# A change to a kernel

A Trainium2 kernel in raw Bass. Each change is traced through the code before it is run; then its result is given, and at the end why.

## The inputs

From the reference program:

~~~python
D_MODEL = 1024
BATCH = 1
SEQ = 512
DEPTH = 2
CHUNK = 64
N_MIXERS = 2
FOX_HEADS = 8
FOX_HEAD_DIM = D_MODEL // FOX_HEADS
Q_BLOCK = 128
RET_HEADS = 4
RET_QK_DIM = D_MODEL // RET_HEADS
RET_V_DIM = 2 * D_MODEL // RET_HEADS
D_FF = -(-8 * D_MODEL // (3 * 256)) * 256
ROPE_BASE = 10000.0
EPS = 1e-6
N_FOX_LAYERS = (DEPTH + 1) // 2
N_RET_LAYERS = DEPTH // 2
N_NSA_LAYERS = (DEPTH + N_MIXERS - 1) // N_MIXERS
N_DIFF_LAYERS = DEPTH // N_MIXERS
REL_BUCKETS = 32
REL_MAX_DIST = 128
N_BIAS_MAPS = 16
NSA_HEADS = 16
NSA_GROUPS = 4
NSA_HPG = NSA_HEADS // NSA_GROUPS
NSA_HEAD_DIM = D_MODEL // NSA_HEADS
NSA_WIDTH = NSA_HEADS * NSA_HEAD_DIM
NSA_KV = NSA_GROUPS * NSA_HEAD_DIM
CMP_BLOCK = 32
CMP_STRIDE = 16
CMP_HIDDEN = 2 * NSA_HEAD_DIM
SEL_BLOCK = 64
SEL_TOPK = 8
WINDOW = 512
NSA_QBLOCK = 64
NSA_SPLIT_SIZES = [NSA_WIDTH] + [NSA_KV] * 6 + [3 * NSA_HEADS, NSA_WIDTH]
NSA_IN = sum(NSA_SPLIT_SIZES)
DIFF_HEADS = 8
DIFF_HALF = D_MODEL // (2 * DIFF_HEADS)
def setup_inputs(seed=0):
    out = dict(first_inputs(seed))
    for name, value in second_inputs(seed + 1).items():
        if name != "x":
            out[name + "_2"] = value
    return out
def setup_inputs(seed=0):
    import zlib
    import numpy as np
    out = dict(_drawn_inputs(seed))
    spreads = {}
    factors = {}
    for name, (base, spread) in spreads.items():
        noise = np.random.default_rng([zlib.crc32(name.encode()), seed]).standard_normal(out[name].shape)
        drawn = base * np.exp(spread * noise) if base else spread * noise
        out[name] = __import__('jax').numpy.asarray(drawn.astype(out[name].dtype))
    for name, factor in factors.items():
        out[name] = (out[name] * factor).astype(out[name].dtype)
    return out
~~~

## The kernel

This version passes the check below. Parts that the changes do not touch are left out, as marked.

~~~python
import math
from contextlib import ExitStack
import numpy as np
import concourse.bass as bass
from concourse import mybir
F32 = mybir.dt.float32
F32R = mybir.dt.float32r
ACT = mybir.ActivationFunctionType
ALU = mybir.AluOpType
AX = mybir.AxisListType
S = 512
D = 1024
# ... lines 13 to 18 left out
RAW_SLOTS, HL_SLOTS = 4, 5
# ... lines 20 to 52 left out
FFG = [(0, 256)] + [(256 + g * 512, 512) for g in range(5)]
SEVENS = (1, 2, 3, 4)
STEPS = (("X", "A11"), ("Y", "S2"), ("W", "S1"), ("X", "A12"), ("Y", "S3"), ("W", "S4"), ("Z", "A22"))
# ... lines 56 to 58 left out
QUADS = ("B11", "B12", "B22", "B21")
# ... lines 60 to 62 left out
UNIT = ("B11", "T1", "T2", "B21", "T3", "B22", "T4")
UNIT_AFTER = {0: (("T1", 0),), 1: (("T1", 1),), 3: (("T2", 0), ("T2", 1)), 4: (("T3", 0),), 5: (("T3", 1),), 6: (("T4", 0),), 7: (("T4", 1),)}
UNIT_STEPS = (("X", "A11"), ("Z", "S1"), ("Y", "S2"), ("X", "A12"), ("Y", "S3"), ("W", "S4"), ("Z", "A22"))
UNIT_BANKS = {"X": (0, 1), "Z": (2, 3), "Y": (4, 5), "W": (6, 7)}
PAIRED_BANKS = (0, 1, 4, 5), (2, 3, 6, 7)
UNIT_PARTS = {"C11": (0, 0), "C12": (0, 1), "C21": (1, 0), "C22": (1, 1)}
def weight_chunks():
    loads, chunks, turn = [], [], [0]
    def slot():
        turn[0] += 1
        return (turn[0] - 1) % RAW_SLOTS
# ... lines 74 to 85 stand in the diff
            for c in range(2):
                chunks.append((2, 512, where[c], form, (n, c)))
    def seven(name, r0, rows, halves):
        first, n = len(loads), len(chunks)
        where = {q: first + k for k, q in enumerate(QUADS)}
# ... lines 91 to 93 left out
        for form in SEVEN:
# ... lines 95 to 99 left out
    def ffn(i):
        def gate_up(g):
            c0, n = FFG[g]
            block8(f"ffi{i}", (c0, n))
            block8(f"ffi{i}", (FF + c0, n))
        def down(g):
            c0, n = FFG[g]
# ... lines 107 to 119 left out
    for b in (0, 2, 1, 3, 5):
        block8("fox", (b * 512, 512))
# ... lines 122 to 131 stand in the diff
                plain("reto", r0, 2, ((half * 512, 512),))
    ffn(1)
# ... lines 134 to 144 left out
        block8("diff", (b * 512, 512))
    block8("diffo", (0, 512))
# ... lines 147 to 152 stand in the diff
DIFF_STEPS = 33
TAIL_PARTS = range(16 * len(DIFF_FILL) - 3, 16 * len(DIFF_FILL))
POST_BANKS = [6, 7, 4, 5]
CMP_BANK = 2
# ... lines 157 to 165 left out
        self.bank = {}
# ... lines 167 to 171 left out
    def up(self, name, *keys, step=1):
        v = self.count.get(name, 0) + step
        self.count[name] = v
        for key in keys:
            self.value[name, key] = v
        self.newest[name.split("_")[0]] = (name, v)
        return self.sem(name), step
    def at(self, name, key):
        if self.counting:
            return self.sem(name), 0
        return self.sem(name), self.value[name, key]
# ... lines 183 to 194 left out
        self.do, self.met = engine, {}
        self.use = self.split = self.held = self.flip = 0
        self.free = {b: [] for b in range(8)}
        self.formed = None
        self.unit = [None, None]
        self.x = [None] * 4
    def wait_ge(self, sem, value):
        if value and self.met.get(id(sem), 0) < value:
            self.met[id(sem)] = value
            self.do.wait_ge(sem, value)
# ... lines 205 to 207 left out
def stage_begins(lane, T, before):
    for engine in ("pe", "act", "dve", "pool"):
        lane.wait_ge(*T.end(engine, before))
class Memory:
    pass
def memory(nc, ctx, I, C, out, scratch, kept):
    M = Memory()
    M.I, M.C, M.scratch = I, C, scratch
    M.kept = kept.rearrange("(t p) n -> p t n", p=128)
    M.x_rows = I["x"][0].rearrange("(t p) n -> p t n", p=128)
    M.out_rows = out[0].rearrange("(t p) n -> p t n", p=128)
    M.W = {
        "fox": I["fox_w_in"][0], "foxo": I["fox_w_out"][0], "ret": I["ret_w_in"][0], "reto": I["ret_w_out"][0],
        "ffi0": I["ffn_w_in"][0], "ffi1": I["ffn_w_in"][1], "ffo0": I["ffn_w_out"][0], "ffo1": I["ffn_w_out"][1],
        "nsa": I["nsa_w_in_2"][0], "nsao": I["nsa_w_out_2"][0], "diff": I["diff_w_in_2"][0], "diffo": I["diff_w_out_2"][0],
    }
    n = [0]
    def sb(stack, name, shape, dt=F32):
        n[0] += 1
        return stack.enter_context(nc.sbuf_tensor(f"{name}_{n[0]}", shape, dt))
    M.bank = [ctx.enter_context(nc.psum_tensor(f"bank{i}", [128, 512], F32)) for i in range(8)]
# ... lines 229 to 233 left out
    M.X = sb(ctx, "x", [128, 4, D])
    M.HTh, M.HTl = sb(ctx, "hTh", [128, 8, S], F32R), sb(ctx, "hTl", [128, 8, S], F32R)
    M.ident = sb(ctx, "ident", [128, 128])
    M.xn = [sb(ctx, "xn", [128, D]) for _ in range(2)]
    M.raw = [sb(ctx, "raw", [128, 1024])[:, :] for _ in range(RAW_SLOTS)]
    M.hl = [(sb(ctx, "wh", [128, 1024], F32R), sb(ctx, "wl", [128, 1024], F32R)) for _ in range(HL_SLOTS)]
    M.smalls = sb(ctx, "smalls", [128, CELLS, 4])
    M.spare = [M.xn[k // 2][:, k % 2 * S:k % 2 * S + S] for k in range(4)]
    def norm_rows(stack, junk=512):
        return sb(stack, "gain", [128, D]), sb(stack, "junk", [128, junk]), sb(stack, "cells", [128, 4, 8])
    M.norm = {}
    with ExitStack() as stack:
        M.norm["n0"] = norm_rows(stack)
        M.factors, M.minus_half, M.nought = sb(stack, "factors", [1, D]), sb(stack, "minus", [1, 128]), sb(stack, "nought", [128, S])
    with ExitStack() as stack:
        f = M.fox = Memory()
        f.qT, f.kT, f.V = sb(stack, "qT", [128, 8, S]), sb(stack, "kT", [128, 8, S]), sb(stack, "V", [128, 4, D])
# ... lines 251 to 263 left out
        f.kept, f.form = [sb(stack, "kept", [128, 2, S]) for _ in range(2)], sb(stack, "form", [128, 1024])
        return f
    with ExitStack() as stack:
        M.ffn = [ffn()]
# ... lines 268 to 271 left out
    with ExitStack() as stack:
        r = M.ret = Memory()
        r.V = sb(stack, "Vr", [128, 4, 2048])
        with ExitStack() as sub:
            r.tmp = [sb(sub, "tmp", [128, 2, S]) for _ in range(2)]
        r.s = forms | {"S4": (sb(stack, "rsh", [128, 4, 256], F32R), sb(stack, "rsl", [128, 4, 256], F32R))}
        r.bst, r.mv, r.cell = sb(stack, "bst", [128, 16, 6]), sb(stack, "mv", [128, 16, 2]), sb(stack, "vcell", [128, 5, 16])
        with ExitStack() as sub:
            r.qk = [sb(sub, "qr", [128, 8, S]), sb(sub, "kr", [128, 8, S])]
            pT0 = sb(sub, "pTr", [128, 4, S])
# ... lines 282 to 293 stand in the diff
        M.form = M.ffn[1].form
        M.gained = [x[:, k:k + 2, :].rearrange("p k c -> p (k c)") for x in (M.ffn[1].sg, M.ffn[1].pr) for k in (0, 2)]
# ... lines 296 to 321 left out
            M.Y = [sb(stack, "Y", [128, 4, D])]
# ... lines 323 to 325 left out
        d.qT, d.kT, d.V, d.Z = (sb(stack, "qd", [128, 8, S]), sb(stack, "kd", [128, 8, S]), sb(stack, "vd", [128, 4, D]),
                                sb(stack, "zd", [128, 8, S]))
# ... lines 328 to 337 left out
        M.Y.append(sb(stack, "Y", [128, 4, D]))
# ... lines 339 to 345 left out
def form_buffer(M, where, name):
# ... lines 347 to 353 stand in the diff
    nk, width, where, form, _ = CHUNKS[n]
    if form is None:
        return M.raw[LOADS[where][5]][:, 0:nk * width]
    if is_unit(n):
        return unit_buffer(M, n, SUMS[form][0] if form in SUMS else form)
    return form_buffer(M, where, SUMS[form][0] if form in SUMS else form)[:, 0:nk * width]
def chunk_loaded(T, n):
    _, _, where, form, first = CHUNKS[n]
    if form in SUMS:
# ... lines 363 to 389 left out
def load_chunk(lane, T, M, n):
    name, r0, nk, cols, _, slot = LOADS[n]
# ... lines 392 to 394 left out
    for c0, k in cols:
        src = M.W[name][r0:r0 + nk * 128, c0:c0 + k].rearrange("(t p) n -> p t n", p=128)
        lane.do.dma_start(view[:, :, a:a + k], src).then_inc(*T.up(f"raw{slot}", n, step=16))
        a += k
def sp_program(sp, T, M):
    at, up = T.at, T.up
    def load_x(t):
# ... lines 402 to 409 stand in the diff
            sp.wait_ge(*at("dve_lo", last))
            if CHUNKS[last][3] is not None:
                sp.wait_ge(*at("dve_form", (CHUNKS[last][4], "T3")))
        load_chunk(sp, T, M, n)
    sp.do.dma_start(M.X[:, 0, 0:512], M.x_rows[:, 0, 0:512]).then_inc(*up("xleft", "x", step=16))
    sp.do.dma_start(M.X[:, 0, 512:1024], M.x_rows[:, 0, 512:1024]).then_inc(*up("x0", "x", step=16))
    sp.do.dma_start(M.factors[:, :], M.I["norm_mix"][0:1, :]).then_inc(*up("ldn0", "row", step=16))
# ... lines 417 to 440 left out
    for half in range(2):
# ... lines 442 to 461 left out
    at, up, I = T.at, T.up, M.I
# ... lines 463 to 496 left out
    at, up, f = T.at, T.up, M.fox
# ... lines 498 to 512 left out
    at, up, b = T.at, T.up, M.bias
# ... lines 514 to 522 left out
def pool_ret(pool, T, M):
    at, up, r = T.at, T.up, M.ret
# ... lines 525 to 531 left out
    for half in range(2):
        for w in range(2):
            for f in (0, 2):
                n, tb = half * 4 + f, r.tmp[c % 2]
                pool.wait_ge(*at("dve_rope", (w, n + 1, "sin")))
                pool.do.tensor_tensor(r.qk[w][:, n, :], r.qk[w][:, n, :], tb[:, 1, :], ALU.subtract).then_inc(*up("pool_rope", (w, n)))
                pool.wait_ge(*at("dve_rope", (w, n + 1, "cos")))
                pool.do.tensor_tensor(r.qk[w][:, n + 1, :], r.qk[w][:, n + 1, :], tb[:, 0, :], ALU.add).then_inc(
                    *up("pool_rope", (w, n + 1), ("pair", c)))
                c += 1
        if half == 0:
# ... lines 543 to 549 stand in the diff
def quarter(x, k, s):
    return x[:, 4 * k:4 * k + 4, 256 * s:256 * s + 256]
def pool_forms(pool, T, M):
    at, up = T.at, T.up
    def step(form, n, a, b, op):
        pool.do.tensor_tensor(M.ret.sum[form], a, b, op).then_inc(*up("pool_s", (form, n)))
        pool.wait_ge(*at("pool_s", (form, n)))
    def h(k, s):
        return quarter(M.HTh, k, s).bitcast(F32)
    def l(k, s):
        return quarter(M.HTl, k, s).bitcast(F32)
    for k in range(0, 8, 4):
        for name, key in turned("n2")(k, None):
            pool.wait_ge(*at(name, key))
    s1, s2, s3, s4 = (M.ret.sum[f] for f in ("S1", "S2", "S3", "S4"))
    step("S1", 0, h(0, 1), h(1, 1), ALU.add)
    step("S1", 1, s1, l(0, 1), ALU.add)
    step("S1", 2, s1, l(1, 1), ALU.add)
# ... lines 568 to 581 stand in the diff
    k, s = {"A11": (0, 0), "A12": (1, 0), "A22": (1, 1), "S3": (0, 1)}[form]
    return quarter(M.HTh, k, s), quarter(M.HTl, k, s)
def pool_nsa(pool, T, M):
    at, up, a, I = T.at, T.up, M.nsa, M.I
# ... lines 586 to 591 left out
    pool.do.dma_start(M.kept, M.X[:, :, :]).then_inc(*up("stx", "kept", step=16))
    def load_bt(h):
        src = bass.AP(tensor=M.scratch.tensor, offset=M.scratch.offset + h * 1024 + 384, ap=[[1, 128], [1, 512]])
# ... lines 595 to 598 left out
    def load_w1(n):
        src = I[f"nsa_cmp_w1_{n}_2"][0].rearrange("(t p) n -> p t n", p=128)
# ... lines 601 to 658 left out
def pool_diff(pool, T, M):
    at, up, d, I = T.at, T.up, M.diff, M.I
# ... lines 661 to 665 left out
    def load_bt(h):
        for m in range(2):
            k = 2 * h + m
            src = bass.AP(tensor=M.scratch.tensor, offset=M.scratch.offset + k * 1024 + 384, ap=[[1, 128], [1, 512]])
# ... lines 670 to 689 left out
    for part, cells in enumerate(OCELLS):
# ... lines 691 to 698 left out
    for name, key in pe.free[b]:
# ... lines 700 to 703 left out
def pe_product(pe, T, M, tag, mode, rows, operand, ready, width, freed, late=None, ahead_of_last=None, banks=None):
# ... lines 705 to 745 left out
    T.bank[tag] = [b]
# ... lines 747 to 750 left out
        for name, key in ready(k, None):
# ... lines 752 to 756 left out
    pe.free[b] = freed(0)
def pe_by_tile(pe, T, M, tags, operand, ready, freed, late=None, closes=None, mode="T", turn_at=3):
# ... lines 759 to 799 left out
    for j, (where, form) in enumerate(STEPS):
# ... lines 801 to 820 left out
def pe_unit(pe, T, M, u, turn):
    at = T.at
    for j, (where, form) in enumerate(UNIT_STEPS):
        n = pe.use
        pe.use += 2
        h, l = ret_form(M, form)
        if form[0] == "S":
            pe.wait_ge(*at("act_rs", form))
            pe.wait_ge(*at("dve_rs", form))
# ... lines 830 to 840 stand in the diff
                pe_bank(pe, T, b)
            elif where in ("X", "Z"):
                pe.wait_ge(*at("act_seed", (u, "Y" if where == "X" else "Z", r)))
            else:
                pe.wait_ge(*at("act_seed", (u, "Y" if j == 2 else "W", r)))
            for c in range(2):
                wh, wl, nk = chunk_views(M, n + c)
                pe_weights(pe, T, n + c)
                for k in range(nk):
                    x, y = h[:, c * nk + k, cols], l[:, c * nk + k, cols]
                    for q, (a, w) in enumerate([(x, wh), (x, wl), (y, wh)]):
                        end = c == 1 and k == nk - 1 and q == 2
                        i = pe.do.matmul(M.bank[b][:, :], a, w[:, k, :], start=j < 2 and c == 0 and k == 0 and q == 0, stop=end,
                                         skip_group_check=True)
                if r == 1 or c == 1:
                    i.then_inc(*T.up("pe_product", *[("ret unit", u, j, r)] * c, *[("chunk", n + c)] * r))
def seven_form(f, g, form):
    a, b = f.ah[g % 2], f.al[g % 2]
    if form in f.s:
# ... lines 860 to 874 left out
    for half in range(2):
# ... lines 876 to 906 left out
    for half in range(2):
# ... lines 908 to 914 left out
        pe.free[bi] = [("act_ht", (norm, t, half)), ("dve_ht", (norm, t, half))]
def dve_frees(name, tag):
    return lambda o: [(name, (tag, o))]
def pe_busy(pe, T, M, times):
    pe.wait_ge(*T.at("dve_half", "nought"))
    for _ in range(times):
# ... lines 921 to 927 left out
        pe.free[b] = [("act_gain", c)]
# ... lines 929 to 941 left out
    at, up, f, h_ = T.at, T.up, M.fox, halves(M)
    ready = turned("n0")
# ... lines 944 to 963 left out
        pe.free[b] = [("dve_max", ("fox", n))]
# ... lines 965 to 971 left out
        pe.free[b] = [("act_pt", ("fox", n))]
# ... lines 973 to 1006 left out
def pe_ffn(pe, T, M, i, late, closes):
    at, up, f, ready, h_ = T.at, T.up, M.ffn[i], turned(late[0]), halves(M)
# ... lines 1009 to 1046 left out
def pe_ret(pe, T, M):
    at, up, r, h_ = T.at, T.up, M.ret, halves(M)
    ready = turned("n2")
    pe.flip ^= 1
    pe_by_tile(pe, T, M, ["ret v0"], h_, ready, lambda tag, o: [("act_out", (tag, o))], late=("n2", {2: (3,)}),
               turn_at=2)
    for half in range(2):
# ... lines 1054 to 1061 stand in the diff
            pe_bank(pe, T, j)
            for w in range(2):
# ... lines 1064 to 1068 left out
            i.then_inc(*up("pe_score", ("ret", h, j)))
            pe.free[j] = [("dve_decay", (h, j))]
    scores(0)
    for h in range(4):
        if h < 3:
            scores(h + 1)
# ... lines 1075 to 1081 stand in the diff
                                 start=j == 0, stop=j == i)
            t.then_inc(*up("pe_pv", ("ret", h, i)))
            pe.free[b] = [("act_y", (h, i))]
    T.note("pe", "ret attention")
    def turn(g):
        banks = T.bank["ret turn", g] = PAIRED_BANKS[g == 2]
        for t in range(4):
            b = banks[t]
            pe_bank(pe, T, b)
            pe.wait_ge(*at("dve_gated", (g, t)))
# ... lines 1092 to 1094 left out
            i.then_inc(*up("pe_turned", ("ret", g, t)))
            pe.free[b] = [("act_ht", ("ret", g, t)), ("dve_ht", ("ret", g, t))]
    def out_group(g):
# ... lines 1098 to 1103 left out
        if g == 3:
            pe_by_tile(pe, T, M, tags, operand, y_ready, lambda tag, o: [("dve_x", (tag, o))], closes=("n3", {1: (0,), 2: (1,), 3: (2,)}))
# ... lines 1106 to 1112 stand in the diff
    out_group(0)
    turn(1)
# ... lines 1115 to 1120 left out
def pe_nsa(pe, T, M):
    at, up, a, h_ = T.at, T.up, M.nsa, halves(M)
    ready = turned("n4")
# ... lines 1124 to 1132 left out
    pe.free[b] = [("dve_pe", 1)]
# ... lines 1134 to 1146 left out
        pe.free[b] = [("act_hid", w)]
# ... lines 1148 to 1157 left out
    pe.free[b] = [("dve_gate", "copy")]
# ... lines 1159 to 1164 left out
    pe.free[b] = [("act_kcmp", "hi"), ("dve_kcmp", "lo")]
# ... lines 1166 to 1171 left out
    pe.free[b] = [("dve_vcmp", "values")]
    pe.flip = 1
# ... lines 1174 to 1185 left out
        pe.free[CMP_BANK] = [("dve_cmp", (2 * t + par, 3, "max")) for par in range(2)]
# ... lines 1187 to 1196 left out
        qs, pe.free[b] = slice(i * 128, i * 128 + 128), [("dve_max", ("nsa", n))]
# ... lines 1198 to 1213 left out
        pe.free[b] = [("dve_pt" if nsa_dve(n) else "act_pt", ("nsa", n))]
# ... lines 1215 to 1267 left out
    at, up, d, h_ = T.at, T.up, M.diff, halves(M)
    ready = turned("n5")
# ... lines 1270 to 1276 left out
    pe.free[b] = [("dve_sub", "subln")]
# ... lines 1278 to 1286 left out
        T.bank[tag] = [6, 7, 6, 7]
# ... lines 1288 to 1325 left out
        pe.free[b] = [("act_pt", ("diff", n))]
# ... lines 1327 to 1348 left out
        pe.free[b] = [("dve_pr", k)]
# ... lines 1350 to 1397 left out
    pe.flip = 0
# ... lines 1399 to 1402 left out
def act_split(act, T, M):
    n = act.split
    if n == len(CHUNKS):
        return
    act.split += 1
    src = chunk_source(M, n)
    act.wait_ge(*chunk_loaded(T, n))
    if n >= HL_SLOTS:
        act.wait_ge(*T.at("pe_product", ("chunk", n - HL_SLOTS)))
    nk, width = CHUNKS[n][0:2]
    if width in BESIDE:
        act.wait_ge(*T.at("pool_blank", "beside"))
        act.do.activation(chunk_views(M, n)[0], src.rearrange("p (t n) -> p t n", t=nk), ACT.Copy).then_inc(*T.up("act_hi", n))
        return
    act.do.activation(M.hl[n % HL_SLOTS][0][:, 0:src.shape[1]], src, ACT.Copy).then_inc(*T.up("act_hi", n))
# ... lines 1418 to 1421 left out
def act_product(act, T, M, chunks, n_out=0, take=None):
    for c in range(chunks):
        if c == chunks - 1:
            for o in range(n_out):
                take(o)
        act_split(act, T, M)
def act_by_tile(act, T, M, take=None, late=None):
# ... lines 1429 to 1441 left out
    _, junk, cells = M.norm[norm]
# ... lines 1443 to 1450 left out
    for half in range(2):
# ... lines 1452 to 1456 left out
        for half in range(2):
# ... lines 1458 to 1495 left out
    at, up, f = T.at, T.up, M.fox
    act_by_tile(act, T, M, late=("n0", {1: (2,), 2: (3,)}))
# ... lines 1498 to 1502 left out
        act.do.activation(u, u, ACT.Exp, scale=-1.0).then_inc(*up("act_f", "exp"))
        act.wait_ge(*at("act_f", "exp"))
        act.do.activation(u, u, ACT.Ln, bias=1.0).then_inc(*up("act_f", "ln"))
# ... lines 1506 to 1523 left out
        act.do.activation(buf, buf, ACT.Exp, bias=mx, scale=-1.0, accum_out=sm).then_inc(*up("act_exp", ("fox", n)))
# ... lines 1525 to 1556 left out
    at, up, f = T.at, T.up, M.ffn[i]
# ... lines 1558 to 1574 left out
    def high(g, form):
        act.wait_ge(*at("dve_sum", (i, g, form)))
        act.do.activation(seven_form(f, g, form)[0], seven_sum(f, form), ACT.Copy).then_inc(*up("act_s", (i, g, form)))
# ... lines 1578 to 1608 left out
        for _ in range(3):
# ... lines 1610 to 1656 left out
        for half in range(2):
# ... lines 1658 to 1673 left out
def act_ret(act, T, M):
    at, up, r = T.at, T.up, M.ret
    def take_v(h):
        def take(o):
            if h == 0:
                stage_begins(act, T, "ffn0")
            act.wait_ge(*at("pe_product", (f"ret v{h}", o)))
            act.do.activation(r.V[:, o, h * 512:h * 512 + 512], M.bank[T.bank[f"ret v{h}"][o]][:, :], ACT.Copy).then_inc(
                *up("act_out", (f"ret v{h}", o)))
        return take
# ... lines 1684 to 1690 stand in the diff
            act.wait_ge(*at("stx", "ret"))
        act.do.activation(ret_form(M, form)[0], M.ret.sum[form], ACT.Copy).then_inc(*up("act_rs", form))
    act_by_tile(act, T, M, take_v(0), late=("n2", {2: (3,)}))
    act_product(act, T, M, 4)
    act_product(act, T, M, 4)
    act_product(act, T, M, 4, 4, take_v(1))
    act_split(act, T, M)
    high("S1")
    act_split(act, T, M)
# ... lines 1700 to 1711 stand in the diff
        for i in (3, 2, 1, 0):
# ... lines 1713 to 1716 left out
            act.wait_ge(*at("pe_pv", ("ret", h, i)))
# ... lines 1718 to 1754 stand in the diff
            act.wait_ge(*at("pe_turned", ("ret", g, t)))
# ... lines 1756 to 1767 stand in the diff
                    seed(u, "Y", "X", 0, i)
                if j == 1:
                    keep(u, i)
                if j == 2:
                    seed(u, "W", "Y", 2, i)
                if j == 3:
                    silu(u, "C11", i)
                if j == 4:
# ... lines 1776 to 1786 stand in the diff
            act_product(act, T, M, 2)
# ... lines 1788 to 1798 left out
def act_nsa(act, T, M):
    at, up, a = T.at, T.up, M.nsa
    bank = T.bank
    act_by_tile(act, T, M)
    def take_c(o):
        stage_begins(act, T, "ffn1")
        act.wait_ge(*at("pe_product", ("nsa c", o)))
        for g2 in range(2):
            g, src = 2 * (o % 2) + g2, M.bank[bank["nsa c"][o]][64 * g2:64 * g2 + 64, :]
# ... lines 1808 to 1827 left out
    def hidden(w):
        act.wait_ge(*at("pe_cmp", ("hidden", w)))
        act.wait_ge(*at("dve_pev", w))
        src = M.bank[bank["nsa hidden", w]][:, 0:128].rearrange("p (g c) -> p g c", g=4)[:, :, 0:31]
# ... lines 1832 to 1913 left out
def act_diff(act, T, M):
# ... lines 1915 to 1963 left out
    def silu(k):
        for o in (k, k + 1):
            act.wait_ge(*at("act_z", (f"diff z{o // 4 * 4}", o % 4)))
        act.do.activation(d.Z[:, k:k + 2, :], d.Z[:, k:k + 2, :], ACT.Silu).then_inc(*up("act_silu", ("diff z", k), ("diff z", k + 1)))
    def high(k):
        act.wait_ge(*at("dve_pr", k))
        act.do.activation(M.HTh[:, k, :], d.pr[k], ACT.Copy).then_inc(*up("act_ht", ("diff o", k)))
# ... lines 1971 to 2009 left out
def dve_split(dve, T, M):
    n = dve.split
    if n == len(CHUNKS):
        return
    dve.split += 1
    src = chunk_source(M, n)
    m = src.shape[1]
    wh, wl = M.hl[n % HL_SLOTS]
    dve.wait_ge(*T.at("act_hi", n))
    nk, width = CHUNKS[n][0:2]
    if width in BESIDE:
        h, l, _ = chunk_views(M, n)
        dve.do.tensor_tensor(l, src.rearrange("p (t n) -> p t n", t=nk), h.bitcast(F32), ALU.subtract).then_inc(*T.up("dve_lo", n))
        return
    dve.do.tensor_tensor(wl[:, 0:m], src, wh[:, 0:m].bitcast(F32), ALU.subtract).then_inc(*T.up("dve_lo", n))
    if is_unit(n):
        base = CHUNKS[n][4][0]
        for form, c in UNIT_AFTER.get(n - base, ()):
            dve_unit_sum(dve, T, M, base + c, n, form)
        return
    for form in AFTER.get(CHUNKS[n][3], ()):
        dve_sum(dve, T, M, n, form)
def dve_unit_sum(dve, T, M, n, done, form):
    where, key = CHUNKS[n][2], CHUNKS[n][4]
    x, y = {"T1": ("B12", "B11"), "T2": ("B22", "T1"), "T3": ("B22", "B12"), "T4": ("B21", "T2")}[form]
    for q in (x, y):
        if q in where:
            dve.wait_ge(*T.at(f"raw{LOADS[where[q]][5]}", where[q]))
    dve.wait_ge(*T.at("dve_lo", done))
# ... lines 2039 to 2045 stand in the diff
        dve.unit[key[1]] = key[0] + 2 * UNIT.index("T2") + key[1]
    buffer = {"T1": "B11", "T2": "form"}
    out, a, b = (unit_buffer(M, n, buffer.get(q, q)) for q in ({"T1": "B11", "T2": "form", "T3": "B12", "T4": "B21"}[form], x, y))
    dve.do.tensor_tensor(out, a, b, ALU.subtract).then_inc(*T.up("dve_form", (key, form)))
def dve_sum(dve, T, M, n, form):
    nk, width, where, own, first = CHUNKS[n]
    x, y = SUMS[form][1:3]
    for q in (x, y):
        if q in where:
            dve.wait_ge(*T.at(f"raw{LOADS[where[q]][5]}", where[q]))
    dve.wait_ge(*T.at("dve_lo", n))
# ... lines 2057 to 2069 left out
def dve_product(dve, T, M, chunks, n_out=0, take=None):
    for c in range(chunks):
        if c == chunks - 1:
            for o in range(n_out):
                take(o)
        dve_split(dve, T, M)
# ... lines 2076 to 2134 left out
def dve_add_and_scale(dve, T, M, norm, tag, half):
    add = dve_add(dve, T, M, tag, half)
# ... lines 2137 to 2180 left out
    def take_v(half):
        def take(o):
            stage_begins(dve, T, "n0")
            dve.wait_ge(*at("pe_product", (f"fox v{half}", o)))
            dve.do.tensor_copy(f.V[:, o, half * 512:half * 512 + 512], M.bank[T.bank[f"fox v{half}"][o]][:, :]).then_inc(
                *up("dve_out", (f"fox v{half}", o)))
        return take
# ... lines 2188 to 2320 left out
    def low(g, form):
        h, l = seven_form(f, g, form)
        dve.wait_ge(*at("act_s", (i, g, form)))
        dve.do.tensor_tensor(l, seven_sum(f, form), h.bitcast(F32), ALU.subtract).then_inc(*up("dve_s", (i, g, form)))
# ... lines 2325 to 2501 left out
def dve_ret(dve, T, M):
    at, up, r = T.at, T.up, M.ret
    cos, sin = r.cs[:, 0, :], r.cs[:, 1, :]
    def take_rope(half, w):
        def take(o):
            n, tag = half * 4 + o, f"ret qk{half}{w}"
            c = 4 * half + 2 * w + o // 2
            ps, tb = M.bank[T.bank[tag][o]][:, :], r.tmp[c % 2]
            stage_begins(dve, T, "ffn0")
            dve.wait_ge(*at("pe_product", (tag, o)))
            dve.wait_ge(*at("ldcs", "turns"))
            if o % 2 == 0:
                dve.do.tensor_tensor(r.qk[w][:, n, :], ps, cos, ALU.mult).then_inc(*up("dve_rope", (w, n, "cos")))
                if c >= 2:
                    dve.wait_ge(*at("pool_rope", ("pair", c - 2)))
                dve.do.tensor_tensor(tb[:, 0, :], ps, sin, ALU.mult).then_inc(*up("dve_rope", (w, n, "sin")))
            else:
                dve.do.tensor_tensor(tb[:, 1, :], ps, sin, ALU.mult).then_inc(*up("dve_rope", (w, n, "sin")))
                dve.do.tensor_tensor(r.qk[w][:, n, :], ps, cos, ALU.mult).then_inc(*up("dve_rope", (w, n, "cos")))
        return take
    dve_by_tile(dve, T, M, late=("n2", {2: (3,)}))
    def low(form):
        h, l = ret_form(M, form)
        dve.wait_ge(*at("act_rs", form))
        dve.do.tensor_tensor(l, M.ret.sum[form], h.bitcast(F32), ALU.subtract).then_inc(*up("dve_rs", form))
    for w in range(2):
        dve_product(dve, T, M, 4, 4, take_rope(0, w))
    dve_product(dve, T, M, 4)
    dve_split(dve, T, M)
    low("S1")
# ... lines 2532 to 2546 stand in the diff
            if h >= 2:
                dve.wait_ge(*at("pe_pv", ("ret", h - 2, 0)))
            elif h == 1:
                for t in (2, 3):
                    dve.wait_ge(*at("pe_turned", ("n2", t, 1)))
            n = 512 - 128 * j
            dve.do.tensor_tensor(r.pT[h % 2][j][:, j * 128:], M.bank[j][:, 0:n], r.DT[:, h, 0:n], ALU.mult).then_inc(*up("dve_decay", (h, j)))
    def normalise(h, i):
# ... lines 2555 to 2562 left out
        dve.do.tensor_scalar(v, var, 1.0, EPS, ALU.mult, ALU.add).then_inc(*up("dve_ycell", (h, i, "v")))
# ... lines 2564 to 2569 left out
        dve.wait_ge(*at("dve_ycell", (key, "half")))
        dve.do.scalar_tensor_tensor(out=o, in0=a, scalar=1.5, in1=y, op0=ALU.add, op1=ALU.mult).then_inc(*up("dve_ycell", (key, "o")))
# ... lines 2572 to 2578 stand in the diff
        if h == 2:
            dve_split(dve, T, M)
# ... lines 2581 to 2600 stand in the diff
        ks = slice(g % 2 * 4, g % 2 * 4 + 4)
        for t in range(4):
            ts = slice(t * 128, t * 128 + 128)
            pv = M.bank[T.bank["ret turn", g][t]][:, :].rearrange("p (k c) -> p k c", k=4)
# ... lines 2605 to 2620 stand in the diff
                if j == 5:
                    join(u, "C12", i)
# ... lines 2623 to 2634 stand in the diff
        if g < 2:
# ... lines 2636 to 2642 left out
def dve_nsa(dve, T, M):
    at, up, a, bank = T.at, T.up, M.nsa, T.bank
    def take_v(o):
        stage_begins(dve, T, "ffn1")
        dve.wait_ge(*at("pe_product", ("nsa v", o)))
        dve.do.tensor_copy(a.V[:, o, :], M.bank[bank["nsa v"][o]][:, :]).then_inc(*up("dve_out", ("nsa v", o)))
    def take_c(o):
        dve.wait_ge(*at("act_kvc", o))
        for g2 in range(2):
            g, src = 2 * (o % 2) + g2, M.bank[bank["nsa c"][o]][64 * g2:64 * g2 + 64, :]
# ... lines 2653 to 2680 left out
    for w in range(2):
        src = by_step(M.bank[bank["nsa positions"]][0:64, w * 32:w * 32 + 32])
# ... lines 2683 to 2720 left out
    def largest(n):
# ... lines 2722 to 2729 left out
        c0 = 32 if beside(n) else 0
# ... lines 2731 to 2797 left out
    def take_v(tag, o):
        half = int(tag[-1])
        stage_begins(dve, T, "nsa")
        dve.wait_ge(*at("pe_product", (tag, o)))
        dve.do.tensor_copy(d.V[:, o, half * 512:half * 512 + 512], M.bank[bank[tag][o]][:, :]).then_inc(*up("dve_out", (tag, o)))
# ... lines 2803 to 2857 left out
    def join(n):
        L = 128 * (n % 4 + 1)
        b0, b1, r1 = d.rows[n % 6][:, 0:L], d.seconds[n % 3][:, 0:L], M.smalls[:, (2 * n + 1) % CELLS, 2:3]
        dve.wait_ge(*at("pool_weigh", ("diff", n, 1)))
        if n % 4 == 3:
            dve.wait_ge(*at("dve_weigh", ("diff", n)))
        dve.do.scalar_tensor_tensor(out=b0, in0=b1, scalar=r1, in1=b0, op0=ALU.mult, op1=ALU.add).then_inc(*up("dve_join", n))
# ... lines 2865 to 2889 left out
    def gated(k):
        dve.wait_ge(*at("pe_turned", ("diff o", k)))
        dve.wait_ge(*at("dve_sub", "subln"))
        dve.wait_ge(*at("act_silu", ("diff z", k)))
        dve.do.scalar_tensor_tensor(out=d.pr[k], in0=M.bank[k % 4][:, :], scalar=d.subl[:, k:k + 1], in1=d.Z[:, k, :], op0=ALU.mult,
                                    op1=ALU.mult).then_inc(*up("dve_pr", k))
    def low(k):
        dve.wait_ge(*at("act_ht", ("diff o", k)))
        dve.do.tensor_tensor(M.HTl[:, k, :], d.pr[k], M.HTh[:, k, :].bitcast(F32), ALU.subtract).then_inc(*up("dve_ht", ("diff o", k)))
# ... lines 2899 to 2956 left out
def kernel(**inputs):
# ... lines 2958 to 2961 left out
    for name in NAMES:
        a = np.ascontiguousarray(inputs[name])
        arrays[f"in_{name}"] = a
        I[name] = nc.dram_tensor(f"in_{name}", a.shape, mybir.dt.from_np(a.dtype), kind="ExternalInput").ap()
# ... lines 2966 to 2969 left out
    scratch = nc.dram_tensor("bias_by_lag", [16, 1024], F32, kind="Internal").ap()
# ... lines 2971 to 2974 left out
~~~

## The check

Each version is built for the chip and then run in the instruction-level simulator with its race detector on. The run must end, and the outputs must be finite and agree with the reference within bounds. A version can fail by a data race, a semaphore race, a deadlock, NaN or inf, wrong values, a read of memory that it has not written, or a refusal by the build. The simulator fills memory that was never written with NaN and refuses most reads of bytes that still belong to an earlier tile.

## Change 1, to the kernel above

~~~diff
--- before.py
+++ after.py
@@ -74,12 +74,12 @@
     def plain(name, r0, nk, cols):
         chunks.append((nk, sum(n for _, n in cols), len(loads), None, None))
         loads.append((name, r0, nk, cols, len(chunks) - 1, slot()))
-    def unit(name, c0):
+    def unit(name, c0, more):
         n, where = len(chunks), ({}, {})
         for q in QUADS:
             for c in range(2):
                 where[c][q] = len(loads)
-                at = slot() if q[1] == "1" else RAW_SLOTS + (c if q == "B22" else 2 + c)
+                at = slot() if q[1] == "1" else more + (c if q == "B22" else 2 + c)
                 loads.append((name, 512 * (int(q[1]) - 1) + 256 * c, 2, ((c0 + 512 * (int(q[2]) - 1), 512),),
                               n + 2 * UNIT.index(HELD[q]) + c, at))
         for form in UNIT:
@@ -122,10 +122,10 @@
     block8("foxo", (0, 512))
     block8("foxo", (512, 512))
     ffn(0)
-    for b in (4, 0, 2, 5, 1, 3, 6, 7):
+    for b in (4, 0, 2, 5, 1, 3):
         block8("ret", (b * 512, 512))
-    for b in (8, 10):
-        unit("ret", b * 512)
+    for b in (6, 8, 10):
+        unit("ret", b * 512, RAW_SLOTS if b > 6 else RAW_SLOTS + 4)
     for g in range(4):
         for half in range(2):
             for r0 in range(g * 512, g * 512 + 512, 256):
@@ -147,6 +147,7 @@
     block8("diffo", (512, 512))
     return loads, chunks
 LOADS, CHUNKS = weight_chunks()
+UNITS = sorted({chunk[4][0] for chunk in CHUNKS if isinstance(chunk[4], tuple)})
 BEFORE = [max((m for m in range(n) if LOADS[m][5] == load[5]), default=None) for n, load in enumerate(LOADS)]
 LOWER_READ = ("chunk", next(n for name, r0, _, cols, n, _ in LOADS if (name, r0, cols[0][0]) == ("nsa", 256, 3120)))
 DIFF_FILL = [("diff q4", "F"), ("diff k4", "F"), ("diff v1", "T"), ("diff z0", "F"), ("diff z4", "F")]
@@ -282,12 +283,15 @@
             r.pT = [[pT0[:, j, :] for j in range(4)], M.spare]
             r.sum = {form: x.rearrange("p (k s) -> p k s", k=4) for form, x in (
                 ("S1", pT0[:, 0:2, :].rearrange("p j c -> p (j c)")), ("S2", pT0[:, 2:4, :].rearrange("p j c -> p (j c)")),
-                ("S3", M.xn[1][:, :]), ("S4", pT0[:, 0:2, :].rearrange("p j c -> p (j c)")))}
+                ("S3", pT0[:, 0:2, :].rearrange("p j c -> p (j c)")), ("S4", pT0[:, 2:4, :].rearrange("p j c -> p (j c)")))}
             r.DT, r.cs = sb(sub, "DT", [128, 4, S]), sb(sub, "cs", [128, 2, S])
         M.raw += [sb(stack, "more", [128, 1024])[:, :] for _ in range(4)]
-        r.form = [sb(stack, "rform", [128, 1024]) for _ in range(2)]
+        M.raw += [r.V[:, 2, 1024:2048], r.V[:, 3, 1024:2048], M.xn[0][:, :], M.xn[1][:, :]]
+        gate_forms = [sb(stack, "rform", [128, 1024])[:, :] for _ in range(2)]
+        r.form = [[r.V[:, c, 1024:2048] for c in range(2)], gate_forms, gate_forms]
         r.gs1 = {"C12": M.spare[0:2], "C22": M.spare[2:4]}
-        r.gs, r.p5 = sb(stack, "gs", [128, 8, S]), sb(stack, "p5", [128, 2, S])
+        r.gs, gate_p5 = sb(stack, "gs", [128, 8, S]), sb(stack, "p5", [128, 2, S])
+        r.p5 = [pT0[:, 0:2, :], gate_p5[:, :, :], gate_p5[:, :, :]]
         M.norm["n3"] = norm_rows(stack)
     with ExitStack() as stack:
         M.ffn.append(ffn())
@@ -347,7 +351,7 @@
     return M.form[:, :] if name == "form" else M.raw[LOADS[where[name]][5]]
 def unit_buffer(M, n, name):
     where, c = CHUNKS[n][2], CHUNKS[n][4][1]
-    return M.ret.form[c][:, :] if name == "form" else M.raw[LOADS[where[name]][5]]
+    return M.ret.form[UNITS.index(CHUNKS[n][4][0])][c] if name == "form" else M.raw[LOADS[where[name]][5]]
 def is_unit(n):
     return isinstance(CHUNKS[n][4], tuple)
 def chunk_source(M, n):
@@ -402,8 +406,13 @@
         sp.do.dma_start(M.X[:, t, :], M.x_rows[:, t, :]).then_inc(*up(f"x{t}", "x", step=16))
     def load_weights(n):
         slot = LOADS[n][5]
-        if BEFORE[n] is None and slot >= RAW_SLOTS:
+        if BEFORE[n] is None and RAW_SLOTS <= slot < RAW_SLOTS + 4:
             sp.wait_ge(*at("pe_score", ("ret", 3, 3)))
+        if BEFORE[n] is None and slot >= RAW_SLOTS + 4:
+            stage_begins(sp, T, "ffn0")
+            for t in (2, 3):
+                for half in range(2):
+                    sp.wait_ge(*at("pe_turned", ("n2", t, half)))
         if BEFORE[n] is not None:
             last = LOADS[BEFORE[n]][4]
             sp.wait_ge(*at("act_hi", last))
@@ -543,7 +552,7 @@
             pool_forms(pool, T, M)
     T.note("pool", "ret attention")
     T.note("pool", "ret gates")
-    pool.wait_ge(*at("pe_product", ("ret unit", 1, 2, 1)))
+    pool.wait_ge(*at("pe_product", ("ret unit", 2, 2, 1)))
     for t in range(4):
         pool.do.dma_start(M.X[:, t, :], M.kept[:, t, :]).then_inc(*up(f"ldx{t}", ("back", "ret"), step=16))
     T.note("pool", "ret")
@@ -568,14 +577,12 @@
     step("S2", 0, s1, h(0, 0), ALU.subtract)
     step("S2", 2, s2, l(0, 0), ALU.subtract)
     pool.wait_ge(*at("dve_rs", "S1"))
-    step("S4", 0, h(1, 0), s2, ALU.subtract)
-    step("S4", 2, s4, l(1, 0), ALU.add)
-    for t in (2, 3):
-        for half in range(2):
-            pool.wait_ge(*at("pe_turned", ("n2", t, half)))
     step("S3", 0, h(0, 0), h(0, 1), ALU.subtract)
     step("S3", 1, s3, l(0, 0), ALU.add)
     step("S3", 2, s3, l(0, 1), ALU.subtract)
+    pool.wait_ge(*at("dve_rs", "S2"))
+    step("S4", 0, h(1, 0), s2, ALU.subtract)
+    step("S4", 2, s4, l(1, 0), ALU.add)
 def ret_form(M, form):
     if form in M.ret.s:
         return [x[:, :, :] for x in M.ret.s[form]]
@@ -830,11 +837,11 @@
         for r in range(2):
             if j == 6 and r == 1:
                 for i in range(2):
-                    pe.free[UNIT_BANKS["X"][i]] = [("act_silu", ("ret g", u, "C11", i))]
+                    pe.free[UNIT_BANKS["X"][i]] = [("act_unit", (u, "C11", i))]
                     pe.free[UNIT_BANKS["Y"][i]] = [("act_seed", (u, "Z", i)), ("dve_unit", (u, "C22", i))]
                     pe.free[UNIT_BANKS["W"][i]] = [("dve_unit", (u, "C12", i))]
-                    pe.free[UNIT_BANKS["Z"][i]] = [("act_silu", ("ret g", u, "C21", i))]
-                if u == 1:
+                    pe.free[UNIT_BANKS["Z"][i]] = [("act_unit", (u, "C21", i))]
+                if u == 2:
                     turn()
             b, cols = UNIT_BANKS[where][r], slice(r * 128, r * 128 + 128)
             if j < 2:
@@ -1054,8 +1061,11 @@
         for w in range(2):
             pe_product(pe, T, M, f"ret qk{half}{w}", "F", 8, h_, ready, 512,
                        lambda o: [("dve_rope", (w, half * 4 + o, "sin")), ("dve_rope", (w, half * 4 + o, "cos"))])
-        pe_product(pe, T, M, f"ret v{1 + half}", "T", 8, h_, ready, 512, dve_frees("act_out", f"ret v{1 + half}"))
-    pe_product(pe, T, M, "ret v3", "T", 8, h_, ready, 512, dve_frees("act_out", "ret v3"))
+        if half == 0:
+            pe_product(pe, T, M, "ret v1", "T", 8, h_, ready, 512, dve_frees("act_out", "ret v1"))
+            pe.flip ^= 1
+    assert T.bank["ret qk11"] == [4, 5, 6, 7]
+    pe_unit(pe, T, M, 0, None)
     def scores(h):
         for j in range(4):
             n = 512 - 128 * j
@@ -1075,7 +1085,10 @@
         for i in (3, 2, 1, 0):
             b = 4 + i
             pe_bank(pe, T, b)
-            pe.wait_ge(*at("act_out", (f"ret v{h}", 3)))
+            if h < 2:
+                pe.wait_ge(*at("act_out", (f"ret v{h}", 3)))
+            else:
+                pe.wait_ge(*(at("act_unit", (0, "C21", 1)) if h == 2 else at("dve_unit", (0, "C12", 1))))
             for j in range(i + 1):
                 pe.wait_ge(*at("dve_decay", (h, j)))
                 t = pe.do.matmul(M.bank[b][:, :], r.pT[h % 2][j][:, i * 128:i * 128 + 128], r.V[:, j, h * 512:h * 512 + 512],
@@ -1106,7 +1119,7 @@
             return
         for half, tag in enumerate(tags):
             pe_product(pe, T, M, tag, "T", 4, operand, y_ready, 512, dve_frees("dve_x", tag), banks=PAIRED_BANKS[half ^ (g == 2)])
-    for u in range(2):
+    for u in (1, 2):
         pe_unit(pe, T, M, u, lambda: turn(0))
     pe.flip = 0
     T.note("pe", "ret gates")
@@ -1684,7 +1697,7 @@
     def high(form):
         act.wait_ge(*at("pool_s", (form, 2)))
         if form == "S3":
-            act.wait_ge(*at("pe_product", ("ret v3", 3)))
+            act.wait_ge(*at("pe_product", ("ret qk11", 3)))
         elif form == "S4":
             act.wait_ge(*at("pool_rope", ("pair", 7)))
         else:
@@ -1700,12 +1713,58 @@
     high("S2")
     act_product(act, T, M, 2)
     act_product(act, T, M, 4)
-    act_product(act, T, M, 4, 4, take_v(2))
-    high("S4")
-    act_product(act, T, M, 2)
-    for o in range(4):
-        take_v(3)(o)
+    def gs(u, q, i):
+        return r.gs1[q][i] if u == 1 and q in r.gs1 else r.gs[:, 4 * UNIT_PARTS[q][0] + 2 * UNIT_PARTS[q][1] + i, :]
+    def bank(where, i):
+        return M.bank[UNIT_BANKS[where][i]][:, :]
+    def seed(u, to, of, j, i):
+        act.wait_ge(*at("pe_product", ("ret unit", u, j, i)))
+        if to == "Z":
+            act.wait_ge(*at("act_seed", (u, "p5", i)))
+        elif u == 0:
+            for part in ("sin", "cos"):
+                act.wait_ge(*at("dve_rope", (1, UNIT_BANKS[to][i], part)))
+        elif u == 1:
+            act.wait_ge(*at("act_y", (3, UNIT_BANKS[to][i] - 4)))
+        else:
+            act.wait_ge(*at("dve_unit", (u - 1, "C22" if to == "Y" else "C12", i)))
+        if to == "Y" and u == 2:
+            act.wait_ge(*at("act_seed", (u - 1, "Z", i)))
+        act.do.activation(bank(to, i), bank(of, i), ACT.Copy).then_inc(*up("act_seed", (u, to, i)))
+    def keep(u, i):
+        act.wait_ge(*at("pe_product", ("ret unit", u, 1, i)))
+        if u == 0:
+            act.wait_ge(*at("dve_rs", "S3"))
+        if u == 2:
+            act.wait_ge(*at("dve_unit", (u - 1, "C12", i)))
+            act.wait_ge(*at("dve_unit", (u - 1, "C22", i)))
+        act.do.activation(r.p5[u][:, i, :], bank("Z", i), ACT.Copy).then_inc(*up("act_seed", (u, "p5", i)))
+    def values(q, i):
+        t = 2 * UNIT_PARTS[q][0] + i
+        act.wait_ge(*at("pe_product", ("ret unit", 0, 3 if q == "C11" else 6, i)))
+        for c in range(2):
+            act.wait_ge(*at("dve_form", (CHUNKS[UNITS[0] + c][4], "T4")))
+            act.wait_ge(*at("dve_lo", UNITS[0] + 2 * UNIT.index("B22") + c))
+        act.do.activation(r.V[:, t, 1024:1536], bank("X" if q == "C11" else "Z", i), ACT.Copy).then_inc(*up("act_unit", (0, q, i)))
     high("S3")
+    for j in range(7):
+        for i in range(2):
+            if j == 0:
+                seed(0, "Y", "X", 0, i)
+            if j == 1:
+                keep(0, i)
+            if j == 2:
+                seed(0, "W", "Y", 2, i)
+            if j == 3:
+                values("C11", i)
+            if j == 4:
+                seed(0, "Z", "Y", 4, i)
+            if j < 6:
+                act_split(act, T, M)
+        if j == 2:
+            high("S4")
+    for i in range(2):
+        values("C21", i)
     for h in range(4):
         if h == 2:
             act_split(act, T, M)
@@ -1718,37 +1777,16 @@
             act.do.activation(r.V[:, i, h * 512:h * 512 + 512], M.bank[4 + i][:, :], ACT.Identity, bias=r.cell[:, 4, m:m + 1],
                               scale=r.cell[:, 3, m:m + 1]).then_inc(*up("act_y", (h, i)))
     T.note("act", "ret attention")
-    def gs(u, q, i):
-        return r.gs1[q][i] if u == 0 and q in r.gs1 else r.gs[:, 4 * UNIT_PARTS[q][0] + 2 * UNIT_PARTS[q][1] + i, :]
-    def bank(where, i):
-        return M.bank[UNIT_BANKS[where][i]][:, :]
-    def seed(u, to, of, j, i):
-        act.wait_ge(*at("pe_product", ("ret unit", u, j, i)))
-        if to == "Z":
-            act.wait_ge(*at("act_seed", (u, "p5", i)))
-        elif u == 0:
-            act.wait_ge(*at("act_y", (3, UNIT_BANKS[to][i] - 4)))
-        else:
-            act.wait_ge(*at("dve_unit", (u - 1, "C22" if to == "Y" else "C12", i)))
-        if to == "Y" and u:
-            act.wait_ge(*at("act_seed", (u - 1, "Z", i)))
-        act.do.activation(bank(to, i), bank(of, i), ACT.Copy).then_inc(*up("act_seed", (u, to, i)))
-    def keep(u, i):
-        act.wait_ge(*at("pe_product", ("ret unit", u, 1, i)))
-        if u:
-            act.wait_ge(*at("dve_unit", (u - 1, "C12", i)))
-            act.wait_ge(*at("dve_unit", (u - 1, "C22", i)))
-        act.do.activation(r.p5[:, i, :], bank("Z", i), ACT.Copy).then_inc(*up("act_seed", (u, "p5", i)))
     def silu(u, q, i):
         if q in ("C11", "C21"):
             act.wait_ge(*at("pe_product", ("ret unit", u, 3 if q == "C11" else 6, i)))
-            if u:
-                act.wait_ge(*at("dve_gated", (2 * (u - 1) + UNIT_PARTS[q][1], 2 * UNIT_PARTS[q][0] + i)))
+            if u == 2:
+                act.wait_ge(*at("dve_gated", (UNIT_PARTS[q][1], 2 * UNIT_PARTS[q][0] + i)))
             src = bank("X" if q == "C11" else "Z", i)
         else:
             act.wait_ge(*at("dve_unit", (u, q, i)))
             src = gs(u, q, i)
-        act.do.activation(gs(u, q, i), src, ACT.Silu).then_inc(*up("act_silu", ("ret g", u, q, i)))
+        act.do.activation(gs(u, q, i), src, ACT.Silu).then_inc(*up("act_unit", (u, q, i)))
     def turn(g):
         ks = slice(g % 2 * 4, g % 2 * 4 + 4)
         for t in range(4):
@@ -1756,12 +1794,12 @@
             act.do.activation(M.HTh[:, ks, t * 128:t * 128 + 128], M.bank[T.bank["ret turn", g][t]][:, :].rearrange("p (k c) -> p k c", k=4),
                               ACT.Copy).then_inc(*up("act_ht", ("ret", g, t)))
     act_split(act, T, M)
-    for u in range(2):
+    for u in (1, 2):
         for j in range(7):
             if j == 6:
                 for i in range(2):
                     silu(u, "C12", i)
-                if u:
+                if u == 2:
                     turn(0)
             for i in range(2):
                 if j == 0:
@@ -1776,11 +1814,11 @@
                     seed(u, "Z", "Y", 4, i)
                 if j == 5:
                     silu(u, "C22", i)
-                if j == 6 and u == 0:
+                if j == 6 and u == 1:
                     silu(u, "C21", i)
                 act_split(act, T, M)
     for i in range(2):
-        silu(1, "C21", i)
+        silu(2, "C21", i)
     T.note("act", "ret gates")
     for g in range(3):
         for _ in range(2):
@@ -2039,7 +2077,10 @@
     if form != "T1":
         dve.wait_ge(*T.at("dve_form", (key, {"T2": "T1", "T3": "T2", "T4": "T2"}[form])))
     if form == "T2":
-        dve.wait_ge(*T.at("pe_score", ("ret", 3, 3)))
+        if key[0] > UNITS[0] + 1:
+            dve.wait_ge(*T.at("pe_score", ("ret", 3, 3)))
+        else:
+            stage_begins(dve, T, "ffn0")
         if dve.unit[key[1]] is not None:
             dve.wait_ge(*T.at("dve_lo", dve.unit[key[1]]))
             dve.wait_ge(*T.at("dve_form", (CHUNKS[dve.unit[key[1]]][4], "T4")))
@@ -2532,15 +2573,41 @@
     dve_split(dve, T, M)
     low("S2")
     dve_product(dve, T, M, 2, 4, take_rope(1, 0))
-    dve_product(dve, T, M, 4, 4, take_rope(1, 1))
     dve_product(dve, T, M, 4)
-    low("S4")
-    dve_product(dve, T, M, 2)
+    for o in range(4):
+        take_rope(1, 1)(o)
+    def gs(u, q, i):
+        if u == 0:
+            return r.V[:, 2 * UNIT_PARTS[q][0] + i, 1536:2048]
+        return r.gs1[q][i] if u == 1 and q in r.gs1 else r.gs[:, 4 * UNIT_PARTS[q][0] + 2 * UNIT_PARTS[q][1] + i, :]
+    def join(u, q, i):
+        dve.wait_ge(*at("act_seed", (u, "Z", i)) if q == "C22" else at("pe_product", ("ret unit", u, 5, i)))
+        dve.wait_ge(*at("act_seed", (u, "p5", i)))
+        if u == 0:
+            for c in range(2):
+                dve.wait_ge(*at("dve_form", (CHUNKS[UNITS[0] + c][4], "T4")))
+        if u == 1:
+            dve.wait_ge(*at("pe_pv", ("ret", 3, 0)))
+        dve.do.tensor_tensor(gs(u, q, i), r.p5[u][:, i, :], M.bank[UNIT_BANKS["Y" if q == "C22" else "W"][i]][:, :], ALU.add).then_inc(
+            *up("dve_unit", (u, q, i)))
+    for j in range(7):
+        if j < 6:
+            dve_split(dve, T, M)
+        if j == 0:
+            low("S3")
+        if j < 6:
+            dve_split(dve, T, M)
+        if j == 2:
+            low("S4")
+        for i in range(2):
+            if j == 4:
+                join(0, "C22", i)
+            if j == 5:
+                join(0, "C12", i)
     def decay(h):
         if h == 0:
             dve.wait_ge(*at("dve_rs", "S4"))
-        elif h == 1:
-            dve.wait_ge(*at("dve_rs", "S3"))
+            dve.wait_ge(*at("dve_unit", (0, "C12", 1)))
         for j in range(4):
             dve.wait_ge(*at("pe_score", ("ret", h, j)))
             dve.wait_ge(*at("lddt", "decay"))
@@ -2572,7 +2639,6 @@
         dve.wait_ge(*at("dve_ycell", (key, "o")))
         dve.do.scalar_tensor_tensor(out=nm, in0=mean, scalar=-1.0, in1=o, op0=ALU.mult, op1=ALU.mult).then_inc(*up("dve_ycell", (h, i, "shift")))
     decay(0)
-    low("S3")
     for h in range(4):
         if h < 3:
             decay(h + 1)
@@ -2581,20 +2647,11 @@
         for i in (3, 2, 1, 0):
             normalise(h, i)
     T.note("dve", "ret attention")
-    def gs(u, q, i):
-        return r.gs1[q][i] if u == 0 and q in r.gs1 else r.gs[:, 4 * UNIT_PARTS[q][0] + 2 * UNIT_PARTS[q][1] + i, :]
-    def join(u, q, i):
-        dve.wait_ge(*at("act_seed", (u, "Z", i)) if q == "C22" else at("pe_product", ("ret unit", u, 5, i)))
-        dve.wait_ge(*at("act_seed", (u, "p5", i)))
-        if u == 0:
-            dve.wait_ge(*at("pe_pv", ("ret", 3, 0)))
-        dve.do.tensor_tensor(gs(u, q, i), r.p5[:, i, :], M.bank[UNIT_BANKS["Y" if q == "C22" else "W"][i]][:, :], ALU.add).then_inc(
-            *up("dve_unit", (u, q, i)))
     def gated(u, q):
         for i in range(2):
-            h, o = 2 * u + UNIT_PARTS[q][1], 2 * UNIT_PARTS[q][0] + i
+            h, o = 2 * (u - 1) + UNIT_PARTS[q][1], 2 * UNIT_PARTS[q][0] + i
             ys = r.V[:, o, h * 512:h * 512 + 512]
-            dve.wait_ge(*at("act_silu", ("ret g", u, q, i)))
+            dve.wait_ge(*at("act_unit", (u, q, i)))
             dve.wait_ge(*at("act_y", (h, o)))
             dve.do.tensor_tensor(ys, ys, gs(u, q, i), ALU.mult).then_inc(*up("dve_gated", (h, o)))
     def turn(g):
@@ -2605,16 +2662,16 @@
             dve.wait_ge(*at("act_ht", ("ret", g, t)))
             dve.do.tensor_tensor(M.HTl[:, ks, ts], pv, M.HTh[:, ks, ts].bitcast(F32), ALU.subtract).then_inc(*up("dve_ht", ("ret", g, t)))
     dve_split(dve, T, M)
-    for u in range(2):
+    for u in (1, 2):
         for j in range(7):
-            if j == 6 and u:
+            if j == 6 and u == 2:
                 turn(0)
             dve_split(dve, T, M)
             dve_split(dve, T, M)
-            if j == 2 and u:
-                gated(0, "C21")
-            if j == 4 and u == 0:
-                gated(0, "C11")
+            if j == 2 and u == 2:
+                gated(1, "C21")
+            if j == 4 and u == 1:
+                gated(1, "C11")
             for i in range(2):
                 if j == 4:
                     join(u, "C22", i)
@@ -2623,12 +2680,12 @@
     T.note("dve", "ret gates")
     dve.x = [("back", "ret")] * 4
     for q in ("C22", "C12"):
-        gated(0, q)
+        gated(1, q)
     for g in range(3):
         for half in range(2):
             if g == 0:
                 for q in (("C11", "C21"), ("C22", "C12"))[half]:
-                    gated(1, q)
+                    gated(2, q)
             dve_product(dve, T, M, 2, 4, dve_add(dve, T, M, f"ret out{g} {half}", half))
         if g == 0:
             turn(1)
~~~

### Trace

1. Hunks in order.
 - `unit(name, c0, more)`: slots for B12/B22 start at `more`.
 - `ret` loads: blocks 6, 7 (v2, v3) become a third unit, with slots 8..11.
 - `UNITS`: sorted first chunk numbers of the three units.
 - Memory: S3 moves to `pT0[0:2]` and S4 to `pT0[2:4]`. `M.raw[8..11]` are V rows 2, 3 (columns 1024:2048), `xn[0]`, `xn[1]`. Unit 0 forms lie in V rows 0, 1; its p5 is `pT0[0:2]`.
 - SP: new first-use waits for slots 8 and up.
 - Pool: the order of S3 and S4, and the wait before the X reload.
 - PE: unit 0 after `ret qk11`, all eight banks; new waits before pv; gate units renumbered 1, 2.
 - ACT: `values`, seven steps of unit 0 before attention, `act_silu` renamed `act_unit`.
 - DVE: `join` for unit 0, the same seven steps, changed waits in `decay`.

2. Loads of unit 0. B22 takes slots 8, 9 and B12 slots 10, 11, all first uses. Does the DMA overwrite live norm rows in `xn`? SP waits `stage_begins(sp, T, "ffn0")` and `pe_turned ("n2", t, half)` for t = 2, 3, the last users of `xn[0]` and `xn[1]`. V is first written by `take_v(0)` under the same stage wait. Units 1 and 2 keep slots 4..7 and the `pe_score (3, 3)` wait. Closed.

3. Sums. S3 overwrites S1 after `dve_rs S1`; S2 was formed earlier on Pool, each step waited for. S4 is written over S2, element for element, after `dve_rs S2`. Could Pool stall there while DVE needs Pool? DVE's `low("S2")` precedes `take_rope(1, 0)`, whose first pairs c = 4, 5 need pairs 2, 3, which Pool finished before the forms. No cycle. `high("S3")` writes quarter A21 of HTh after `ret qk11` tile 3, the last product reading it, and after Pool's own S3 read.

4. PSUM of unit 0. Y and W (banks 4..7) are seeded by ScalarE after `dve_rope (1, bank, part)`. Key n = 4 + o is numerically the bank, given the asserted `[4, 5, 6, 7]`. The Trainium skill's PSUM page says ScalarE writes do not set `has_written`, so the adding matmuls rely on bits already set. The 512-wide qk11 products set them in banks 4..7, and step j = 1 sets those of Z. Closed.

5. p5. `keep(0, i)` writes `pT0[0:2]` after `dve_rs S3`, the last read of that sum. `decay(0)` then writes pT0 after `dve_unit (0, "C12", 1)`, DVE's last p5 read. Closed.

6. Split counts for ACT. From the end of `act_by_tile`: 4 + 4 + 4, then 1 + 1, then 2, then 4 = 20. With by-tile taken as four like the block it accompanies, that is 24, exactly the chunk count of the six blocks. So the lead X on entry to the ret stage is also the lead on entry to the unit 0 loop. Chunk n waits for product chunk n − 5, and the natural lead of one block is X = 4. The by-tile line is left out, so a bound is wanted.
 The earlier version made 30 such splits for 32 chunks, leaving L0 = X − 2 chunks of the first unit split before attention. On DVE the split of unit chunk 3 calls T2, which waited for `pe_score ("ret", 3, 3)`. Scores of head 3 need decay of head 2, later in DVE's program. The passing version therefore had L0 ≤ 3, so X ≤ 5. ACT makes the same printed sequence of split counts.

7. Does ACT's `values("C11", i)` wait on something ACT itself must still produce? The lines:
 `act.wait_ge(*at("dve_lo", UNITS[0] + 2 * UNIT.index("B22") + c))` for c = 0, 1.
 `UNIT.index("B22")` is 5, so these are unit chunks 10 and 11. They apply to C11 as well as C21.

8. The ACT loop by hand with X = 4, unit chunks 0..3 already split:
 - j = 0: seed Y 0, split 4; seed Y 1, split 5.
 - j = 1: keep, split 6; keep, split 7.
 - j = 2: seed W, split 8; seed W, split 9; then `high("S4")`.
 - j = 3, i = 0: `values("C11", 0)`, before the split of chunk 10.
 There ACT waits for `dve_lo` of chunks 10 and 11. DVE's split of chunk 10 begins `dve.wait_ge(*T.at("act_hi", n))`, and `act_hi` for 10 is issued by ACT's `act_split` after `values`. ACT waits for DVE and DVE waits for ACT.

9. Can another lead open the cycle? With X = 5, chunk 10 is split by the end of j = 2, but chunk 11 is not, and c = 1 still demands it. Only X = 6 would have both split in time, which step 6 excludes for the paired ACT and DVE sequence. Nor can an older increment meet the wait: `up` gives each chunk a larger count of one `dve_lo` semaphore, so chunk 11's value is reached only by its own split.

10. Does something earlier stop the machine? T2, T3 and T4 are formed after chunks 3, 4/5 and 6/7. In place of `pe_score`, T2 for unit 0 waits for the ffn0 stage end. PE steps 0..3 need chunks 0..7 and seeds Y. Chunk 9's buffer wait needs product chunk 4, at step j = 2, reached once Y is seeded. `high("S4")` needs pair 7, which follows DVE's rope (1, 1), before the loop. ACT therefore reaches `values("C11", 0)`.

11. Remaining places. The C11 write over T2 needs the T4 wait, since T4 = B21 − T2; that wait is satisfiable, as T4 follows chunks 6 and 7. The C21 call comes after all 12 loop splits, so chunks 10 and 11 are available there. `decay(1)` writes `xn` after T3 has been split. The unit 1 and 2 renumbering, with `gs1` for u == 1, `gated(u - 1)` and Pool's reload wait on unit 2, is consistent.

12. Weighing. Operands, banks and buffer reuse close. The certain fault is the cycle at ACT j = 3: C11 waits for the low split of B22, whose high split stands later on the same engine. It holds on every schedule, and comes before any output is written. The forecast is a deadlock; the remaining doubt is the omitted by-tile count.

Verdict before the run: it deadlocks (chance of passing: 5 in 100).

### Result

The version deadlocked.

~~~text
DeadlockException: Deadlock detected!
simulate(): machine quiescent with 10 timeline(s) still parked — deadlock:
  Core 0: ACT waits for DVE, DVE waits for ACT.
  Core 0: ACT is stuck at I-12287 (Activation, kernel.py:1748): s_dve_lo (Sem109) is 146 and must be >= 147. DVE I-15650 (TensorTensor, kernel.py:2062) would add 1, but DVE is stuck at it; 201 more instructions would add to it.
  Core 0: DVE is stuck at I-15650 (TensorTensor, kernel.py:2062): s_act_hi (Sem108) is 146 and must be >= 147. ACT I-12290 (Activation, kernel.py:1430) would add 1, but comes 2 instructions after I-12287, where ACT is stuck; 201 more instructions would add to it.
  Core 0: PL is stuck at I-19086 (DMACopy, kernel.py:557): s_pe_product (Sem110) is 302 and must be >= 338. PE I-4151 (Matmult, kernel.py:860) would add 1, but comes 6 instructions after I-4145, where PE is stuck; 424 more instructions would add to it.
  Core 0: PE is stuck at I-4145 (EventSemaphore, just before kernel.py:860): s_act_hi (Sem108) is 146 and must be >= 147. ACT I-12290 (Activation, kernel.py:1430) would add 1, but comes 2 instructions after I-12287, where ACT is stuck; 201 more instructions would add to it.
~~~

## Trying a fix

Step 8 holds: ACT needs `s_dve_lo` 147, unit chunk 10, while DVE needs `s_act_hi` 147, issued two ACT instructions later. C11 overwrites only T2, so its B22 wait must go. C21 keeps it; `join` C22, which overwrites B22 too, must receive it explicitly on DVE.

~~~diff
--- before.py
+++ after.py
@@ -1745,5 +1745,6 @@
         for c in range(2):
             act.wait_ge(*at("dve_form", (CHUNKS[UNITS[0] + c][4], "T4")))
-            act.wait_ge(*at("dve_lo", UNITS[0] + 2 * UNIT.index("B22") + c))
+            if q == "C21":
+                act.wait_ge(*at("dve_lo", UNITS[0] + 2 * UNIT.index("B22") + c))
         act.do.activation(r.V[:, t, 1024:1536], bank("X" if q == "C11" else "Z", i), ACT.Copy).then_inc(*up("act_unit", (0, q, i)))
     high("S3")
@@ -2587,4 +2588,6 @@
             for c in range(2):
                 dve.wait_ge(*at("dve_form", (CHUNKS[UNITS[0] + c][4], "T4")))
+                if q == "C22":
+                    dve.wait_ge(*at("dve_lo", UNITS[0] + 2 * UNIT.index("B22") + c))
         if u == 1:
             dve.wait_ge(*at("pe_pv", ("ret", 3, 0)))
~~~

C11 now waits only for its product and T4, which follows both reads of T2, so ACT reaches splits 10 and 11. DVE calls `join` C22 after splitting chunks 13 and 14, so its added B22 wait can be met. No space or count changes. The remaining risk is a race or wrong value in the attention and gate stages, which the deadlock kept from running; the printed waits there appear to close. Chance of passing: 80 in 100.

The patched version passed the check.

The run confirms that ACT and DVE pass the cycle and the later stages; the patched version was not run on a chip. It cures the fault and drops no part of the change. "147, unit chunk 10" is false: it is chunk 11. "ACT reaches splits 10 and 11" errs too, since 10 was done. "must receive it" is too strong: DVE's own split of chunk 14 stands before `join` C22, and the T1 sum after it waits for that chunk's `dve_lo`, which covers both B22 splits.

## Why change 1 failed

An overwrite of a reused buffer has to be ordered after the last readers of its bytes, and no wait may ask for work that can be done only after the waiting instruction. `values("C11", 0)` waited for the low split of chunk 11, which needs the high split that stands after it on ACT. C11 fills V rows 0 and 1, the T2 buffers, last read by T4. C21 fills rows 2 and 3, B22's slots 8 and 9, after the loop's splits. Before the change, r.form had tiles of its own and no slot lay in V, so `take_v` needed no such wait.

PE's place gives the chunk. Its next increment is one chunk's 2 × 3 matmuls away, and at r = 0 only c = 1 increments. Its 36 missing increments up to Pool's target are 3 in j = 5, 3 in j = 6, 21 in unit 1 and 9 through j = 2 of unit 2. PE therefore stands at j = 5, r = 0, c = 1: chunk 11.

The cycle is in the program's own semaphores, so a chip would hang as well (not run); the Trainium skill's page on debugging hangs lists unsatisfiable semaphore waits as a cause.

The trace in hindsight. The forecast was right. Steps 7 and 8 decided it, with the right wait and cycle but the wrong member. Step 8's "X = 4" and "before the split of chunk 10" are false: the lead was 5, so j = 0..2 split chunks 5 to 10, and only chunk 11 was missing. Its "`act_hi` for 10 is issued by ACT's `act_split` after `values`" falls with it. Step 6 called 4 "the natural lead" on left-out by-tile lines, but its bound X ≤ 5 holds, and step 9 covered X = 5, where c = 1 still blocks.

Step 2's "B12 slots 10, 11" is false as well, and so is step 1's "slots for B12/B22": `q[1] == "1"` sends B11 and B12 to the rotating slots, and slots 10 and 11, in `xn`, hold B21 and then T4. Step 11 should therefore have traced `decay(1)` against T4's splits, not T3's. PE's step 6 needs those splits and precedes the scores that `decay(1)` waits for, so the conclusion stands. The result shows that ACT and PE reached this point, as step 10 argued for ACT.

To carry over. When a buffer-reuse wait is placed inside an interleaved loop of two engines, count which chunk each has split by that call, see that each overwrite is ordered after the last readers of its own bytes, and check that no wait asks for work that stands behind it on its own engine or depends on such work.
